# Engine assignment of the elementwise adds in the seven-product projection path (weight sums, output sums, residual add)

A Trainium2 kernel in Tile, reviewed for correctness before it was run.

## The reference

~~~python
import jax, jax.numpy as jnp
from jax import lax
import numpy as np
D_MODEL = 1024
BATCH = 1
SEQ = 512
DEPTH = 2
N_A = DEPTH // 2
N_B = DEPTH - N_A
N_HEADS = 16
HEAD_DIM = D_MODEL // N_HEADS
CONV_W = 3
D_FF = 2816
Q_BLOCK = 128
EPS = 1e-6
kernel_name = "yoco_shortconv_fox_hybrid"
def rmsnorm(x, g):
    xf = x.astype(jnp.float32)
    y = xf * lax.rsqrt(jnp.mean(xf * xf, axis=-1, keepdims=True) + EPS)
    return (y * g).astype(x.dtype)
def causal_dwconv(u, w):
    width = w.shape[0]
    s = u.shape[1]
    up = jnp.pad(u, ((0, 0), (width - 1, 0), (0, 0)))
    return sum(up[:, i:i + s] * w[i] for i in range(width))
def short_conv_mixer(xn, w_in, conv_w, w_out):
    proj = xn @ w_in
    b, c, h = jnp.split(proj, 3, axis=-1)
    u = causal_dwconv(c * h, conv_w)
    return (b * u) @ w_out
def conv_ffn(xn, w_up, conv_w, w_down):
    up = xn @ w_up
    a, g = jnp.split(up, 2, axis=-1)
    a = causal_dwconv(a, conv_w)
    return (jax.nn.silu(a) * g) @ w_down
def forgetting_attention(q, k, v, c):
    bsz, nh, s_len, hd = q.shape
    nb = s_len // Q_BLOCK
    scale = hd ** -0.5
    qb = q.reshape(bsz, nh, nb, Q_BLOCK, hd).transpose(2, 0, 1, 3, 4)
    cb = c.reshape(bsz, nh, nb, Q_BLOCK).transpose(2, 0, 1, 3)
    kpos = jnp.arange(s_len)
    def one_block(args):
        q_i, c_i, i = args
        s = jnp.einsum('bhqd,bhkd->bhqk', q_i, k, preferred_element_type=jnp.float32) * scale
        s = s + c_i[..., None] - c[:, :, None, :]
        qpos = i * Q_BLOCK + jnp.arange(Q_BLOCK)
        s = jnp.where(kpos[None, :] <= qpos[:, None], s, -jnp.inf)
        p = jax.nn.softmax(s, axis=-1)
        return jnp.einsum('bhqk,bhkd->bhqd', p.astype(v.dtype), v)
    o = lax.map(one_block, (qb, cb, jnp.arange(nb)))
    return o.transpose(1, 0, 3, 2, 4).reshape(bsz, s_len, nh * hd)
def setup_inputs(seed: int = 0) -> dict:
    key = jax.random.key(seed)
    ks = jax.random.split(key, 17)
    f32 = jnp.float32
    out_scale = (2 * DEPTH) ** -0.5
    def nrm(k, shape, scale):
        return jax.random.normal(k, shape, f32) * scale
    def gain(k, shape):
        return 1.0 + 0.02 * jax.random.normal(k, shape, f32)
    x = nrm(ks[0], (BATCH, SEQ, D_MODEL), 1.0)
    attn_norm = gain(ks[1], (DEPTH, D_MODEL))
    ffn_norm = gain(ks[2], (DEPTH, D_MODEL))
    a_w_in = nrm(ks[3], (N_A, D_MODEL, 3 * D_MODEL), D_MODEL ** -0.5)
    a_conv = nrm(ks[4], (N_A, CONV_W, D_MODEL), CONV_W ** -0.5)
    a_w_out = nrm(ks[5], (N_A, D_MODEL, D_MODEL), out_scale * D_MODEL ** -0.5)
    kv_norm = gain(ks[6], (D_MODEL,))
    w_kvf = jnp.concatenate([
        nrm(ks[7], (D_MODEL, 2 * D_MODEL), D_MODEL ** -0.5),
        nrm(ks[8], (D_MODEL, N_HEADS), 0.1 * D_MODEL ** -0.5),
    ], axis=1)
    b_f = jax.random.uniform(ks[9], (N_HEADS,), f32, 1.0, 6.0)
    k_norm = gain(ks[10], (HEAD_DIM,))
    b_w_qg = nrm(ks[11], (N_B, D_MODEL, 2 * D_MODEL), D_MODEL ** -0.5)
    q_norm = gain(ks[12], (N_B, HEAD_DIM))
    b_w_out = nrm(ks[13], (N_B, D_MODEL, D_MODEL), out_scale * D_MODEL ** -0.5)
    ffn_w_up = nrm(ks[14], (DEPTH, D_MODEL, 2 * D_FF), D_MODEL ** -0.5)
    ffn_conv = nrm(ks[15], (DEPTH, CONV_W, D_FF), CONV_W ** -0.5)
    ffn_w_down = nrm(ks[16], (DEPTH, D_FF, D_MODEL), out_scale * D_FF ** -0.5)
    return {"x": x, "attn_norm": attn_norm, "ffn_norm": ffn_norm,
            "a_w_in": a_w_in, "a_conv": a_conv, "a_w_out": a_w_out,
            "kv_norm": kv_norm, "w_kvf": w_kvf, "b_f": b_f, "k_norm": k_norm,
            "b_w_qg": b_w_qg, "q_norm": q_norm, "b_w_out": b_w_out,
            "ffn_w_up": ffn_w_up, "ffn_conv": ffn_conv, "ffn_w_down": ffn_w_down}
def reference(x, attn_norm, ffn_norm, a_w_in, a_conv, a_w_out, kv_norm, w_kvf, b_f,
              k_norm, b_w_qg, q_norm, b_w_out, ffn_w_up, ffn_conv, ffn_w_down):
    bsz, s_len, d = x.shape
    k = v = c = None
    for l in range(DEPTH):
        if l < N_A:
            xn = rmsnorm(x, attn_norm[l])
            x = x + short_conv_mixer(xn, a_w_in[l], a_conv[l], a_w_out[l])
        else:
            if l == N_A:
                h = rmsnorm(x, kv_norm)
                kvf = h @ w_kvf
                k_s = kvf[..., :d].reshape(bsz, s_len, N_HEADS, HEAD_DIM)
                v_s = kvf[..., d:2 * d].reshape(bsz, s_len, N_HEADS, HEAD_DIM)
                f_logit = (kvf[..., 2 * d:] + b_f).astype(jnp.float32)
                k = rmsnorm(k_s, k_norm).transpose(0, 2, 1, 3)
                v = v_s.transpose(0, 2, 1, 3)
                c = jnp.cumsum(jax.nn.log_sigmoid(f_logit), axis=1).transpose(0, 2, 1)
            j = l - N_A
            xn = rmsnorm(x, attn_norm[l])
            qg = xn @ b_w_qg[j]
            q = rmsnorm(qg[..., :d].reshape(bsz, s_len, N_HEADS, HEAD_DIM), q_norm[j])
            q = q.transpose(0, 2, 1, 3)
            o = forgetting_attention(q, k, v, c)
            o = o * jax.nn.sigmoid(qg[..., d:])
            x = x + o @ b_w_out[j]
        xn = rmsnorm(x, ffn_norm[l])
        x = x + conv_ffn(xn, ffn_w_up[l], ffn_conv[l], ffn_w_down[l])
    return x
_drawn_inputs = setup_inputs
def setup_inputs(seed=0):
    import zlib
    import numpy as np
    out = dict(_drawn_inputs(seed))
    spreads = {}
    factors = {'attn_norm': 3.323,
     'ffn_norm': 5.113,
     'kv_norm': 25.968,
     'k_norm': 24.21,
     'q_norm': 29.185}
    for name, (base, spread) in spreads.items():
        noise = np.random.default_rng([zlib.crc32(name.encode()), seed]).standard_normal(out[name].shape)
        drawn = base * np.exp(spread * noise) if base else spread * noise
        out[name] = __import__('jax').numpy.asarray(drawn.astype(out[name].dtype))
    for name, factor in factors.items():
        out[name] = (out[name] * factor).astype(out[name].dtype)
    return out
~~~

## The kernel before

This version passed the check below.

Parts that the change does not touch are left out, as marked.

~~~python
from contextlib import ExitStack, contextmanager
import concourse.bass as bass
import concourse.tile as tile
from concourse import mybir
from concourse._compat import with_exitstack
F32 = mybir.dt.float32
F32R = mybir.dt.float32r
BF16 = mybir.dt.bfloat16
AF = mybir.ActivationFunctionType
ALU = mybir.AluOpType
PSUM = bass.MemoryType.PSUM
DRAM = bass.MemoryType.DRAM
P = 128
T = 512
D = 1024
KT = D // P
HT = T // 2
H = 16
NP = H // 2
HD = 64
DFF = 2816
JT = DFF // P
NB = T // P
EPS = 1e-6
PG = {"mix": 0, "ffn0": 8, "kv": 16, "attn": 24, "ffn1": 32}
PC_A = 40
PC_F = (64, 64 + 66)
PC_QN = 196
PC_KN = 197
PC_BF = 198
NPAR = 208
C_ID = 0
C_MASK = 128
C_E = 256
C_ET = 384
NCST = 384 + 1024
@with_exitstack
def trunk(ctx: ExitStack, tc: tile.TileContext, x_t, a_in, a_out, up0, down0, wk, wv, wf, wqg, b_out,
          up1, down1, par, cst, out_t):
    nc = tc.nc
    const = ctx.enter_context(tc.tile_pool(name="const", bufs=1))
    misc = ctx.enter_context(tc.tile_pool(name="misc", bufs=8))
    small = ctx.enter_context(tc.tile_pool(name="small", bufs=3))
    normed_ = ctx.enter_context(tc.tile_pool(name="norm", bufs=16))
    raws_ = ctx.enter_context(tc.tile_pool(name="raw", bufs=4))
    banks = {n: ctx.enter_context(tc.tile_pool(name=n, bufs=b, space=PSUM))
             for n, b in (("mm", 2), ("st", 4), ("at", 2))}
    dram = ctx.enter_context(tc.tile_pool(name="dram", bufs=1, space=DRAM))
    pool = {}
    def stage(*sizes):
        pools = ExitStack()
        pool.clear()
        for name, bufs in sizes:
            if name.startswith("pad"):
                pools.enter_context(tc.tile_pool(name=name, bufs=1)).tile([P, bufs // 4], F32, tag=name,
                                                                          name=f"{name}_{len(pool)}_{len(sizes)}")
                continue
            pool[name] = pools.enter_context(tc.tile_pool(name=name, bufs=bufs))
        return pools
    count = [0]
    def new(pool, tag, shape, dtype, **kw):
        count[0] += 1
        return pool.tile(shape, dtype, tag=tag, name=f"{tag}_{count[0]}", **kw)
# ... lines 64 to 83 left out
    pr = const.tile([P, NPAR], F32, tag="pr", name="pr")
    cs = const.tile([P, C_ET], F32, tag="cs", name="cs")
    pools = stage(("g", 16), ("sum", 4), ("gl", 16), ("pad", 64), ("w", 12))
    x = [GL() for _ in range(KT)]
    ones = const.tile([P, P], F32R, tag="ones", name="ones")
# ... lines 89 to 92 left out
    one1 = const.tile([P, 16], F32, tag="one1", name="one1")
# ... lines 94 to 110 left out
        yield from parts(raw, D)
    def mac(ps, lh, rh, first, last):
        for h in range(2):
            f = slice(h * T // 2, (h + 1) * T // 2)
            go, end = first and h == 0, last and h == 1
            nc.tensor.matmul(ps[:, f], lhsT=lh[0], rhs=rh[0][:, f], start=go, stop=False, skip_group_check=True)
            nc.tensor.matmul(ps[:, f], lhsT=lh[0], rhs=rh[1][:, f], start=False, stop=False, skip_group_check=True)
            nc.tensor.matmul(ps[:, f], lhsT=lh[1], rhs=rh[0][:, f], start=False, stop=end, skip_group_check=True)
    class Line:
        def __init__(self, ahead, loads):
            self.units, self.loaded, self.ready = [], 0, 0
            self.cap, self.rawcap = ahead, loads
            self.pending = []
        def add(self, unit):
            unit.line, unit.at = self, len(self.units)
            self.units.append(unit)
            return unit
        def load_to(self, n):
            while self.loaded < min(n, len(self.units)):
                self.units[self.loaded].load()
                self.loaded += 1
        def use(self, unit, since=None):
            need, k = 0, (since or unit).at
            while k < len(self.units):
                need += self.units[k].size
                if need > self.cap and k > (since or unit).at + 1:
                    break
                k += 1
            self.load_to(k)
            while self.ready < k:
                self.pending.append(self.units[self.ready].prepare())
                next(self.pending[-1])
                self.ready += 1
            if unit.raws == 1 and k < len(self.units) and self.units[k].raws == 2:
                self.load_to(k + 1)
                self.units[k].add_up()
            need, n = 0, self.ready
            while n < len(self.units):
                need += self.units[n].raws
                if need > self.rawcap:
                    break
                n += 1
            self.load_to(n)
        def use_next(self, unit):
            if unit.at + 1 < len(self.units):
                self.use(self.units[unit.at + 1], unit)
        def step(self):
            next(self.pending[-1], None)
        def mid(self, hold=0):
            while len(self.pending) > hold:
                for _ in self.pending.pop(0):
                    pass
    class One:
        size, raws = 2, 1
        def __init__(self, src):
            self.src = src
        def load(self):
            self.raw = R()
            nc.sync.dma_start(out=self.raw, in_=self.src)
        def prepare(self):
            self.w = list(parts(self.raw, D))
            yield
    def gemm(unit, xs, hold=0):
        if unit.at >= unit.line.ready or not hold:
            unit.line.use(unit)
        unit.line.mid(hold)
        ps = mmps()
        for k, w in enumerate(unit.w):
            mac(ps, w, xs[k], k == 0, k == KT - 1)
        return ps
    def gemm2(units, xs, hold=1, between=None):
        for unit in units:
            unit.line.use(unit)
            unit.line.mid()
            if between is not None:
                between()
                between = None
        pss = [mmps() for _ in units]
        for ks in (range(KT - hold), range(KT - hold, KT)):
            for unit, ps in zip(units, pss):
                for k in ks:
                    mac(ps, unit.w[k], xs[k], k == 0, k == KT - 1)
        return pss
    def split(src, hi=None, lo=None, eng=None):
        hi = hi if hi is not None else G(F32R)
        lo = lo if lo is not None else GL(F32R)
        nc.scalar.copy(out=hi, in_=src)
        (eng or nc.vector).tensor_tensor(out=lo, in0=src, in1=hi.bitcast(F32), op=ALU.subtract)
        return hi, lo
    def scaled_split(src, gain, at=None):
        hi, lo = at or (G(F32R), G(F32R))
        chain["split"] = nc.scalar.activation(out=hi, in_=src, func=AF.Copy, scale=gain)
        chain["low"] = nc.vector.scalar_tensor_tensor(out=lo, in0=src, scalar=gain, in1=hi.bitcast(F32),
                                                      op0=ALU.mult, op1=ALU.subtract)
        return hi, lo
    chain = {}
    def ordered(ins, to):
        if to is not None:
            tc.add_manual_dep(ins.ins, to.ins.name,
                              mybir.DependencyInfo(mybir.DependencyClass.NoSync, mybir.DependencyReason.DATA),
                              reason="table set")
        return ins
    @contextmanager
    def in_order(*engines):
        traced = nc.cur_bb.bb.instructions
        n = len(traced)
        yield
        for eng in engines:
            own = [i for i in list(traced)[n:] if i.engine == eng.engine]
            for a, b in zip(own[:-1], own[1:]):
                tc.add_manual_dep(b, a.name, mybir.DependencyInfo(mybir.DependencyClass.NoSync,
                                                                  mybir.DependencyReason.DATA), reason="in order")
    def use_exp_ln():
        ins = nc.scalar.preload_act_table_set("natural_log_exp_and_others")
        chain["set"] = ordered(ins, chain.get("silu"))
    def act_el(**kw):
        chain["exp"] = ordered(nc.scalar.activation(**kw), chain["set"])
    def act_silu(**kw):
        chain["silu"] = ordered(nc.scalar.activation(**kw), chain.get("exp"))
    def rsqrt(out, v, n, tmp):
        a, b = tmp
        act_el(out=a[:n], in_=v[:n], func=AF.Ln)
        act_el(out=a[:n], in_=a[:n], func=AF.Exp, scale=-0.5)
        nc.scalar.activation(out=b[:n], in_=a[:n], func=AF.Square)
        nc.vector.scalar_tensor_tensor(out=b[:n], in0=v[:n], scalar=-0.5, in1=b[:n], op0=ALU.mult, op1=ALU.mult)
        nc.vector.scalar_tensor_tensor(out=out[:n], in0=b[:n], scalar=1.5, in1=a[:n], op0=ALU.add, op1=ALU.mult)
    class Norm:
        def __init__(self, gain):
            self.gain = PG[gain]
            self.acc = None
            self.xs = []
        def add(self, k):
            self.split(k)
            self.square(k)
        def split(self, k):
            g = self.gain + k
            self.xs.append(scaled_split(x[k], pr[:, g:g + 1], (N(), N())))
        def square(self, k, eng=None):
            sq = M()
            nc.scalar.activation(out=sq, in_=x[k], func=AF.Square)
            if self.acc is not None:
                (eng or nc.gpsimd).tensor_tensor(out=sq, in0=sq, in1=self.acc, op=ALU.add)
            self.acc = sq
        def fold(self):
            self.acc = split(self.acc, M(F32R), M(F32R))
        def finish(self):
            ps = bank("at")
            if not isinstance(self.acc, tuple):
                self.fold()
            hi, lo = self.acc
            nc.tensor.matmul(ps, lhsT=ones, rhs=hi, start=True, stop=False)
            nc.tensor.matmul(ps, lhsT=ones, rhs=lo, start=False, stop=True)
            v = new(const, "v1", [P, T], F32, bufs=1)
            r = new(const, "r", [P, T], F32, bufs=1)
            nc.vector.tensor_scalar(out=v, in0=ps, scalar1=1.0 / D, scalar2=EPS, op0=ALU.mult, op1=ALU.add)
            rsqrt(r, v, P, (M(), M()))
            return r, v
    def blocks(t, n=HT):
        return t.rearrange("p (a c) -> p a c", c=n)
    def operands(f, between=None):
        t, v = S(), blocks(f)
        tv = blocks(t)
        nc.vector.tensor_tensor(out=tv[:, 0:2], in0=v[:, 0:4:3], in1=v[:, 1:2].to_broadcast([P, 2, HT]),
                                op=ALU.subtract)
        for out, in0, in1 in ((2, tv[:, 1], v[:, 0]), (3, tv[:, 2], v[:, 2])):
            nc.vector.scalar_tensor_tensor(out=tv[:, out], in0=in0, scalar=-1.0, in1=in1, op0=ALU.mult, op1=ALU.subtract)
        ops = {}
        for names, src in (("13", v[:, 0:4:3]), ("57", tv[:, 0:2]), ("64", tv[:, 2:4])):
            hi, lo = G(F32R), GL(F32R)
            nc.scalar.copy(out=blocks(hi), in_=src)
            nc.vector.tensor_tensor(out=blocks(lo), in0=src, in1=blocks(hi).bitcast(F32), op=ALU.subtract)
            for h, n in enumerate(names):
                ops[n] = hi[:, h * HT:(h + 1) * HT], lo[:, h * HT:(h + 1) * HT]
            if between is not None and names == "57":
                between()
        g = G(F32R)
        nc.scalar.copy(out=g[:, 0:HT], in_=v[:, 2])
        nc.vector.tensor_tensor(out=g[:, HT:T], in0=v[:, 2], in1=g[:, 0:HT].bitcast(F32), op=ALU.subtract)
        ops["2"] = g[:, 0:HT], g[:, HT:T]
        return ops
    class Seven:
        size, raws = 7, 2
        def __init__(self, src, n):
            self.n, self.src = n, src
            self.b = n * P
        def load(self):
            b = self.b
            self.raw = R(), R()
            for h, r in enumerate(self.raw):
                nc.sync.dma_start(out=r[:, 0:2 * b], in_=self.src[:, 2 * h * b:2 * (h + 1) * b])
        done = None
        def add_up(self):
            if self.done is None:
                b, (r0, r1) = self.b, self.raw
                s, s2 = self.done = S(), S()
                nc.gpsimd.tensor_tensor(out=blocks(s[:, 0:2 * b], b), in0=blocks(r0[:, 0:2 * b], b),
                                        in1=blocks(r1[:, b:2 * b], b).to_broadcast([P, 2, b]), op=ALU.add)
                nc.gpsimd.tensor_tensor(out=s2[:, 0:b], in0=s[:, 0:b], in1=r0[:, b:2 * b], op=ALU.add)
                nc.gpsimd.tensor_tensor(out=s2[:, b:2 * b], in0=s2[:, 0:b], in1=r1[:, 0:b], op=ALU.add)
        def prepare(self):
            self.add_up()
            b, (r0, r1), (s, s2) = self.b, self.raw, self.done
            self.w = {}
            for names, raw in (("14", r0), ("75", s), ("63", s2), ("2", r1)):
                n = len(names) * b
                hi = W(F32R)
                lo = hi[:, n:2 * n] if len(names) == 1 else W(F32R)
                nc.scalar.copy(out=hi[:, 0:n], in_=raw[:, 0:n])
                nc.vector.tensor_tensor(out=lo[:, 0:n], in0=raw[:, 0:n], in1=hi[:, 0:n].bitcast(F32), op=ALU.subtract)
                for h, m in enumerate(names):
                    self.w[m] = hi[:, h * b:(h + 1) * b], lo[:, h * b:(h + 1) * b]
                if names in ("14", "75"):
                    yield
        def go(self, names, xs, ks):
            l, r = slice(0, HT), slice(HT, T)
            for m in names:
                ps = {"1": self.b0[:, l], "2": self.b0[:, l], "5": self.b0[:, r], "3": self.b0[:, r],
                      "7": self.b1[:, r], "4": self.b1[:, r], "6": self.b1[:, l]}[m]
                for p in ks:
                    c = slice(p * P, (p + 1) * P)
                    wh, wl = (z[:, c] for z in self.w[m])
                    xh, xl = xs[p][m]
                    nc.tensor.matmul(ps, lhsT=wh, rhs=xh, start=m in "17" and p == 0, stop=False, skip_group_check=True)
                    nc.tensor.matmul(ps, lhsT=wh, rhs=xl, start=False, stop=False, skip_group_check=True)
                    nc.tensor.matmul(ps, lhsT=wl, rhs=xh, start=False, stop=p == self.n - 1, skip_group_check=True)
        def begin(self):
            self.b0, self.b1 = mmps(), mmps()
        def early(self, names, xs, ks):
            for m in names:
                self.go(m, xs, ks)
                if self.n - 1 in ks and m in "56":
                    s = M()
                    nc.scalar.copy(out=s, in_=self.b0 if m == "5" else self.b1)
                    if m == "5":
                        self.v = s
                    else:
                        self.s = s
        def sums(self):
            nc.vector.tensor_tensor(out=self.v, in0=self.v, in1=self.s, op=ALU.add)
            nc.gpsimd.tensor_tensor(out=self.v[:, HT:T], in0=self.v[:, 0:HT], in1=self.v[:, HT:T], op=ALU.add)
        def late(self, names, xs):
            self.go(names, xs, range(self.n))
    def conv(src, col):
        y = M()
        nc.scalar.activation(out=y, in_=src, func=AF.Copy, scale=pr[:, col + 2:col + 3])
        nc.vector.scalar_tensor_tensor(out=y[:, 1:T], in0=src[:, 0:T - 1], scalar=pr[:, col + 1:col + 2],
                                       in1=y[:, 1:T], op0=ALU.mult, op1=ALU.add)
        nc.vector.scalar_tensor_tensor(out=y[:, 2:T], in0=src[:, 0:T - 2], scalar=pr[:, col:col + 1],
                                       in1=y[:, 2:T], op0=ALU.mult, op1=ALU.add)
        return y
    def back(m, src=None):
        t = new(misc, "ld", [P, T], F32, bufs=3)
        nc.sync.dma_start(out=t, in_=(src or xsp)[m])
        return t
    def project(src, hs, norm, pss):
        for m in range(KT):
            if m < len(pss):
                ps = pss[m]
            else:
                ps = gemm(src[m], hs)
            old = back(m)
            x[m] = G()
            nc.vector.tensor_tensor(out=x[m], in0=ps, in1=old, op=ALU.add)
            if norm is not None:
                norm.add(m)
            nc.sync.dma_start(out=xsp[m], in_=x[m])
    class Project:
        def __init__(self, line, src, n):
            self.n = n
            self.sevens = [line.add(Seven(z, n)) for z in src]
        def prefetch(self):
            line = self.sevens[0].line
            line.use(self.sevens[0])
            line.mid(len(line.pending) and line.ready == self.sevens[1].at + 1)
            if line.ready == self.sevens[1].at:
                line.use(self.sevens[1], self.sevens[0])
        def run(self, xs, norm, last=False, hold=False, old=None):
            n, sevens = self.n, self.sevens
            if hold:
                for sv, names in zip(sevens[:2], ("1576", "157")):
                    sv.begin()
                    sv.early(names, xs, range(n - 1))
                for sv, names in zip(sevens[:2], ("1576", "157")):
                    sv.early(names, xs, (n - 1,))
            for q, sv in enumerate(sevens):
                if hold and q < 2:
                    if q == 1:
                        sv.line.use_next(sv)
                        self.store(0, norm, last, (0,))
                        sv.early("6", xs, range(n))
                        self.store(0, norm, last, (1,))
                else:
                    if q == 0:
                        sv.line.use(sv)
                    sv.begin()
                    sv.early("15", xs, range(n))
                    sv.line.use_next(sv)
                    if q:
                        self.store(q - 1, norm, last, (0,))
                    sv.early("76", xs, range(n))
                    if sv.line.pending:
                        sv.line.step()
                    if q:
                        self.store(q - 1, norm, last, (1,))
                olds = [back(m, old) for m in (2 * q, 2 * q + 1)]
                sv.sums()
                nc.gpsimd.tensor_tensor(out=olds[0][:, HT:T], in0=olds[0][:, HT:T], in1=sv.v[:, 0:HT], op=ALU.add)
                sv.line.mid()
                sv.late("234", xs)
                self.end(q, sv, last, olds)
            self.store(q, norm, last)
        def end(self, q, sv, last, old):
            l, r = slice(0, HT), slice(HT, T)
            m0, m1 = 2 * q, 2 * q + 1
            for m in (m0, m1):
                x[m] = GL()
            o0, o1 = old
            nc.vector.tensor_tensor(out=x[m1], in0=o1, in1=sv.v, op=ALU.subtract)
            nc.vector.tensor_tensor(out=x[m1][:, l], in0=x[m1][:, l], in1=sv.b1[:, r], op=ALU.subtract)
            if last:
                nc.scalar.dma_start(out=out_t[m1], in_=x[m1])
            if last and q == KT // 2 - 1:
                for f, eng in ((r, nc.scalar), (l, nc.sync)):
                    nc.vector.tensor_tensor(out=x[m0][:, f], in0=sv.b0[:, f], in1=o0[:, f], op=ALU.add)
                    eng.dma_start(out=out_t[m0][:, f], in_=x[m0][:, f])
            else:
                nc.vector.tensor_tensor(out=x[m0], in0=sv.b0, in1=o0, op=ALU.add)
                if last:
                    nc.sync.dma_start(out=out_t[m0], in_=x[m0])
        def store(self, q, norm, last, which=(0, 1)):
            for m in (2 * q + z for z in which):
                if not last:
                    nc.sync.dma_start(out=xsp[m], in_=x[m])
                if norm is not None:
                    norm.add(m)
    def half(f, k):
        return f[:, (k % 2) * T:(k % 2 + 1) * T]
    def mixer(line, norm, nxt, first):
        tiles_ = {}
        for i, c in [(1, 0), (1, 1), (1, 2)] + [(i, c) for i in range(2, KT) for c in range(3)]:
            tiles_[i, c] = line.add(One(a_in[i, c]))
        out = Project(line, a_out, KT // 2)
        seq = ffn_line(line, up0, down0)
        bu = []
        for i in range(KT):
            ph, pc, pb = first if i == 0 else (None, None, None)
            if i == 1:
                ph = early
            elif i:
                ph = gemm(tiles_[i, 0], norm.xs)
            if i == 0:
                norm.fold()
                early = gemm(tiles_[1, 0], norm.xs)
                r, _ = norm.finish()
                r2 = M()
                nc.scalar.activation(out=r2, in_=r, func=AF.Square)
            hr = M()
            nc.vector.tensor_tensor(out=hr, in0=ph, in1=r2, op=ALU.mult)
            if pc is None:
                pc = gemm(tiles_[i, 1], norm.xs)
            if i == KT - 1:
                out.prefetch()
            ch = M()
            nc.vector.tensor_tensor(out=ch, in0=pc, in1=hr, op=ALU.mult)
            u = conv(ch, PC_A + 3 * i)
            nc.gpsimd.tensor_tensor(out=u, in0=u, in1=r, op=ALU.mult)
            if pb is None:
                pb = gemm(tiles_[i, 2], norm.xs, i == KT - 1)
            if i % 2 == 0:
                f = S()
            nc.vector.tensor_tensor(out=half(f, i), in0=pb, in1=u, op=ALU.mult)
            if i % 2:
                bu.append(operands(f, line.step if i == KT - 1 else None))
        out.run(bu, nxt, hold=True, old=x_t)
        return seq
    def ffn_line(line, up, down):
        seq, k0 = [], 0
        for j in range(JT):
            seq.append(("up", j, [line.add(One(up[j, c])) for c in range(2)]))
            if j in (6, 14, JT - 1):
                n = (j + 1) // 2 - k0
                seq.append(("down", j, Project(line, [z[:, 4 * k0 * P:4 * (k0 + n) * P] for z in down], n)))
                k0 += n
        return seq
    def ffn(seq, col, norm, nxt, last=False):
        r = None
        us, late = [], None
        for kind, j, w in seq:
            if kind == "down":
                if j < JT - 1:
                    w.run(us, None)
                    us = []
                else:
                    late()
                    w.run(us, nxt, last=last, hold=True)
                continue
            if late:
                late()
                late = None
            if j == 0:
                pa, pg = gemm2(w, norm.xs, between=norm.fold)
                r, _ = norm.finish()
            else:
                pa = gemm(w[0], norm.xs)
            if j == JT - 1:
                part = seq[-1][2]
                part.prefetch()
            a = M()
            nc.vector.tensor_tensor(out=a, in0=pa, in1=r, op=ALU.mult)
            y = conv(a, col + 3 * j)
            act_silu(out=y, in_=y, func=AF.Silu)
            if j > 0:
                pg = gemm(w[1], norm.xs, j == JT - 1)
            g = M()
            nc.vector.tensor_tensor(out=g, in0=pg, in1=r, op=ALU.mult)
            if j % 2 == 0:
                f = S()
            def late(g=g, y=y, j=j, f=f):
                end = j == JT - 1
                (nc.vector if end else nc.gpsimd).tensor_tensor(out=half(f, j), in0=g, in1=y, op=ALU.mult)
                if j % 2:
                    us.append(operands(f, part.sevens[0].line.step if end else None))
    def attention(norm, nxt_norm):
        xkv = norm.xs
        use_exp_ln()
        csp = dram.tile([H, T], F32, tag="csp", name="csp")
        et0 = G(F32R)
        et1 = G(F32R)
        etf = [M(), M()]
        E = const.tile([P, P], F32R, tag="E", name="E")
        identb = const.tile([P, P], BF16, tag="identb", name="identb")
        maskb = const.tile([P, P], BF16, tag="maskb", name="maskb")
        nc.vector.tensor_copy(out=E, in_=cs[:, C_E:C_E + P])
        nc.vector.tensor_copy(out=identb, in_=ident)
        nc.vector.tensor_copy(out=maskb, in_=cs[:, C_MASK:C_MASK + P])
        for q, (a, b) in enumerate(zip(etf, (et0, et1))):
            nc.sync.dma_start(out=a, in_=cst[:, C_ET + q * T:C_ET + (q + 1) * T])
            nc.vector.tensor_copy(out=b, in_=a)
        def ET(t):
            return (et0, et1)[t // 4][:, (t % 4) * P:(t % 4 + 1) * P]
        qg = const.tile([P, 16], F32, tag="qg", name="qg")[:, 0:1]
        nc.vector.tensor_scalar_mul(out=qg, in0=pr[:, PC_QN:PC_QN + 1], scalar1=HD ** -0.5)
        kg = pr[:, PC_KN:PC_KN + 1]
        wfr = M()
        nc.sync.dma_start(out=wfr[:, 0:KT * H], in_=wf)
        whl = G(F32R)[:, 0:KT * 48].rearrange("p (k c) -> p k c", c=48)
        nc.vector.memset(whl.bitcast(F32), 0.0)
        wfv = wfr[:, 0:KT * H].rearrange("p (k h) -> p k h", h=H)
        nc.vector.tensor_copy(out=whl[:, :, 0:H], in_=wfv)
        nc.vector.tensor_tensor(out=whl[:, :, 32:48], in0=wfv, in1=whl[:, :, 0:H].bitcast(F32), op=ALU.subtract)
        vs = [[] for _ in range(NB)]
        r = rt = None
        for half in range(2):
            pv = [bank(n) for n in (("mm", "mm", "st", "st"), ("st", "st", "mm", "mm"))[half]]
            for u in range(4):
                raw = R()
                nc.sync.dma_start(out=raw, in_=wv[half, u])
                w = []
                for c in (0, T):
                    hi = new(pool["whi"], "whi", [P, T], F32R)
                    lo = new(pool["wlo"], "wlo", [P, T], F32R)
                    nc.scalar.copy(out=hi, in_=raw[:, c:c + T])
                    nc.vector.tensor_tensor(out=lo, in0=raw[:, c:c + T], in1=hi.bitcast(F32), op=ALU.subtract)
                    w.append((hi, lo))
                def step(t, k2):
                    k = 2 * u + k2
                    q = slice(t * P, (t + 1) * P)
                    mac(pv[t], (xkv[k][0][:, q], xkv[k][1][:, q]), w[k2], k == 0, k == KT - 1)
                if u < 3:
                    for k2 in range(2):
                        for t in range(NB):
                            step(t, k2)
                    if half == 0 and u == 1:
                        r, v1 = norm.finish()
                    if half == 0 and u == 2:
                        rt = const.tile([P, 16], F32, tag="rt", name="rt")[:, 0:NB]
                        tp = bank("st")
                        for i in range(NB):
                            nc.tensor.transpose(out=tp[:, i * H:(i + 1) * H], in_=r[:H, i * P:(i + 1) * P],
                                                identity=ident[:H, :H])
                        nc.vector.tensor_copy(out=rt, in_=tp[:, 0:NB * H].rearrange("p (i h) -> p i h", h=H)[:, :, 0])
                else:
                    for t in range(NB):
                        for k2 in range(2):
                            step(t, k2)
            for t in range(NB):
                for e in range(2):
                    v = G(F32R)
                    vs[t].append(v)
                    v = v.rearrange("p (c s d) -> p c s d", s=2, d=HD)
                    src = pv[t][:, e * 256:e * 256 + 256].rearrange("p (c d) -> p c d", d=HD)
                    nc.scalar.activation(out=v[:, :, e], in_=src, func=AF.Copy, scale=rt[:, t:t + 1])
                    nc.vector.scalar_tensor_tensor(out=v[:, :, 1 - e], in0=src, scalar=rt[:, t:t + 1],
                                                   in1=v[:, :, e].bitcast(F32), op0=ALU.mult, op1=ALU.subtract)
        pf = bank("at")
        for k in range(KT):
            nc.tensor.matmul(pf[:48], lhsT=whl[:, k, :], rhs=xkv[k][0], start=k == 0, stop=False)
            nc.tensor.matmul(pf[:48], lhsT=whl[:, k, :], rhs=xkv[k][1], start=False, stop=k == KT - 1)
        z, a, b = M(), M(), M()
        nc.scalar.copy(out=z[:H], in_=pf[32:48])
        nc.vector.tensor_tensor(out=z[:H], in0=pf[:H], in1=z[:H], op=ALU.add)
        nc.vector.tensor_tensor(out=z[:H], in0=z[:H], in1=r[:H], op=ALU.mult)
        nc.vector.tensor_scalar_add(out=z[:H], in0=z[:H], scalar1=pr[:H, PC_BF:PC_BF + 1])
# ... lines 614 to 622 left out
        nc.vector.tensor_tensor(out=a[:H], in0=a[:H], in1=c[:H], op=ALU.mult)
        nc.vector.tensor_tensor(out=a[:H], in0=a[:H], in1=b[:H], op=ALU.add)
        nc.vector.tensor_tensor(out=z[:H], in0=z[:H], in1=a[:H], op=ALU.add)
        cc = M()
        nc.vector.tensor_tensor_scan(out=cc[:H], data0=z[:H], data1=z[:H], initial=0.0,
                                     op0=ALU.add, op1=ALU.bypass)
        nc.sync.dma_start(out=csp, in_=cc[:H])
        cq = const.tile([P, NB, H], F32, tag="cq", name="cq")
# ... lines 631 to 672 left out
        def raw_head(ps, at=None):
# ... lines 674 to 676 left out
            nc.scalar.activation(out=sq, in_=ps, func=AF.Square)
            return raw, split(sq, M(F32R), M(F32R), nc.gpsimd)
        def sums(pss, m, sq, first, last):
            nc.tensor.matmul(pss[:H], lhsT=E[:, m * H:(m + 1) * H], rhs=sq[0], start=first, stop=False)
# ... lines 681 to 686 left out
        def roots(pss, yy):
            v, a = M(), M()
            nc.vector.scalar_tensor_tensor(out=v[:H], in0=pss[:H], scalar=1.0 / HD, in1=ev, op0=ALU.mult, op1=ALU.add)
            y = M()
            rsqrt(y, v, H, (a, M()))
            nc.vector.tensor_copy(out=yy[:H], in_=y[:H])
            nc.vector.tensor_tensor(out=yy[32:48], in0=y[:H], in1=yy[:H].bitcast(F32), op=ALU.subtract)
        def normed(raw, yy, t, gain, eng=None):
# ... lines 695 to 697 left out
            nc.vector.scalar_tensor_tensor(out=k, in0=raw, scalar=gain, in1=ps, op0=ALU.mult, op1=ALU.mult)
            return split(k, eng=eng or nc.gpsimd)
        kraw, qraw, qsq, sgs = {}, {}, {}, {}
        pss = bank("at")
# ... lines 702 to 743 left out
        class Pair:
# ... lines 745 to 765 left out
            def scores(self, i):
# ... lines 767 to 774 left out
                for e in range(2):
                    nc.tensor.matmul(pss[e][:, q], lhsT=identb, rhs=maskb, start=False, stop=True)
                    nc.vector.tensor_tensor_reduce(out=self.at(e, i), in0=pss[e][:, 0:w], in1=self.nck[e][:, 0:w],
                                                   op0=ALU.add, op1=ALU.max, scale=1.0, scalar=-3.0e38,
                                                   accum_out=self.mx[:, e, i:i + 1])
            def softmax(self, i):
                cqt = cq[:, i, 2 * self.t:2 * self.t + 2]
                mx, bb, sm = (z[:, :, i] for z in (self.mx, self.bb, self.sm))
                nc.vector.tensor_tensor(out=mx, in0=mx, in1=cqt, op=ALU.add)
                nc.vector.tensor_tensor(out=bb, in0=cqt, in1=mx, op=ALU.subtract)
                for e in range(2):
# ... lines 786 to 788 left out
                for e in range(2):
                    s = self.at(e, i)
                    nc.gpsimd.tensor_scalar(out=s, in0=s, scalar1=sm[:, e:e + 1], scalar2=1.0,
                                            op0=ALU.mult, op1=ALU.mult)
            def transposed(self, cols):
# ... lines 794 to 807 left out
            def gate(self):
# ... lines 809 to 811 left out
                for e in range(2):
                    nc.vector.tensor_tensor(out=o[rows[e]], in0=self.po[e][rows[e]], in1=o[rows[e]], op=ALU.add)
                nc.gpsimd.tensor_tensor(out=o, in0=o, in1=sgs[self.t], op=ALU.mult)
                gated = split(o, eng=nc.gpsimd if self.t < NP - 2 else nc.vector)
                if self.t < NP - 1:
                    later(1, lambda: og.append(gated))
# ... lines 818 to 899 left out
        line = Line(8, 2)
        project([line.add(One(z)) if m >= len(kept) else None for m, z in enumerate(b_out)], og, nxt_norm, kept)
    use_exp_ln()
    xsp = dram.tile([KT, P, T], F32, tag="xsp", name="xsp")
# ... lines 904 to 920 left out
    for k in range(3, KT):
        load_x(k)
    nc.gpsimd.dma_start(out=cs, in_=cst[:, 0:C_ET])
    ws = [[], [], []]
    def split_w(i):
# ... lines 926 to 928 left out
    with in_order(nc.scalar, nc.vector):
        for k in range(KT):
            n1.split(k)
            for i in range(3):
                if k in (0, 2):
                    split_w(i)
                mac(first[i], ws[i][k], n1.xs[k], k == 0, k == KT - 1)
    pinned = nc.scalar, nc.vector, nc.gpsimd
    n2 = Norm("ffn0")
    line = Line(12, 4)
# ... lines 939 to 952 left out
def kernel(**inputs):
# ... lines 954 to 1008 left out
    args = [nc.dram_tensor(k, arrays[k].shape, F32, kind="ExternalInput").ap() for k in order]
    args.append(nc.dram_tensor("out_t", (KT, P, T), F32, kind="ExternalOutput").ap())
# ... lines 1011 to 1016 left out
~~~

## The change

The seven-product block scheme needs sums of weight blocks before its splits, and sums of product blocks and residuals after its matmuls. These float32 adds ran on GpSimd; the change issues all five on VectorE, which is faster for two-input elementwise work. Operands, shapes, tile pools and arithmetic stay as they were. The aim is to shorten the wait for prepared weights and for the residual sum.

~~~diff
--- before.py
+++ after.py
@@ -302,12 +302,12 @@
         def add_up(self):
             if self.done is None:
                 b, (r0, r1) = self.b, self.raw
                 s, s2 = self.done = S(), S()
-                nc.gpsimd.tensor_tensor(out=blocks(s[:, 0:2 * b], b), in0=blocks(r0[:, 0:2 * b], b),
+                nc.vector.tensor_tensor(out=blocks(s[:, 0:2 * b], b), in0=blocks(r0[:, 0:2 * b], b),
                                         in1=blocks(r1[:, b:2 * b], b).to_broadcast([P, 2, b]), op=ALU.add)
-                nc.gpsimd.tensor_tensor(out=s2[:, 0:b], in0=s[:, 0:b], in1=r0[:, b:2 * b], op=ALU.add)
-                nc.gpsimd.tensor_tensor(out=s2[:, b:2 * b], in0=s2[:, 0:b], in1=r1[:, 0:b], op=ALU.add)
+                nc.vector.tensor_tensor(out=s2[:, 0:b], in0=s[:, 0:b], in1=r0[:, b:2 * b], op=ALU.add)
+                nc.vector.tensor_tensor(out=s2[:, b:2 * b], in0=s2[:, 0:b], in1=r1[:, 0:b], op=ALU.add)
         def prepare(self):
             self.add_up()
             b, (r0, r1), (s, s2) = self.b, self.raw, self.done
             self.w = {}
@@ -346,9 +346,9 @@
                     else:
                         self.s = s
         def sums(self):
             nc.vector.tensor_tensor(out=self.v, in0=self.v, in1=self.s, op=ALU.add)
-            nc.gpsimd.tensor_tensor(out=self.v[:, HT:T], in0=self.v[:, 0:HT], in1=self.v[:, HT:T], op=ALU.add)
+            nc.vector.tensor_tensor(out=self.v[:, HT:T], in0=self.v[:, 0:HT], in1=self.v[:, HT:T], op=ALU.add)
         def late(self, names, xs):
             self.go(names, xs, range(self.n))
     def conv(src, col):
         y = M()
@@ -413,9 +413,9 @@
                     if q:
                         self.store(q - 1, norm, last, (1,))
                 olds = [back(m, old) for m in (2 * q, 2 * q + 1)]
                 sv.sums()
-                nc.gpsimd.tensor_tensor(out=olds[0][:, HT:T], in0=olds[0][:, HT:T], in1=sv.v[:, 0:HT], op=ALU.add)
+                nc.vector.tensor_tensor(out=olds[0][:, HT:T], in0=olds[0][:, HT:T], in1=sv.v[:, 0:HT], op=ALU.add)
                 sv.line.mid()
                 sv.late("234", xs)
                 self.end(q, sv, last, olds)
             self.store(q, norm, last)
~~~

## The check

The check is the build for the chip, then a run in the instruction-level simulator with its race detector on. The run must end, and the outputs must be finite and agree with the reference within bounds. The ways it can end:

A. it passes
B. a data race: two accesses to the same memory (SBUF, PSUM or DRAM) that nothing orders, a PSUM bank conflict among them
C. a semaphore race: a wait that different increments can meet, or an increment or clear that is not ordered with a wait and can change what the wait sees
D. deadlock or hang: instructions wait on each other for ever, whether the build finds the cycle, the simulator stops, or the run times out
E. NaN or inf turns up in an output or on the way
F. wrong values: finite, but they differ from the reference by more than the check allows
G. a read of memory that was never written or still holds another tile's data, or an access out of bounds
H. the build refuses the kernel: no space, an operand or instruction that the hardware rules do not allow, or a check of the builder such as low-precision accumulation
I. the chip stops the program with an error

## The review, before the run

**Operands and numerics.** All five adds are float32 `tensor_tensor` on SBUF tiles that start at partition 0. The Trainium skill's VectorE page warns about two SBUF inputs in different quadrants, and that does not arise here. The `to_broadcast` input has the same form as the one VectorE already runs in `operands`. The in-place adds read and write identical ranges. The arithmetic is unchanged, so wrong values and NaN are unlikely.

**Races and PSUM.** Tile derives the waits from tile accesses, and no semaphore is written by hand. None of the moved adds touches PSUM. `sums` reads `self.v` and `self.s`, which are SBUF copies made by ScalarE. `olds` comes from `back`, a DMA that Tile tracks, with three `ld` buffers for two live tiles.

**Slots against engine order (least trusted).** `in_order` chains every instruction of an engine to the one before it. `pinned = nc.scalar, nc.vector, nc.gpsimd` stands just before the `Line(12, 4)` that feeds the mixer. The lines that use `pinned` are left out, but its place suggests that it covers the mixer and the FFN. Under that pin, a VectorE instruction waiting for a slot holds back every later VectorE instruction. The question is therefore whether `add_up` can wait for a slot that only later VectorE work frees.

The `sum` pool has 4 slots. `f` and `t` in the mixer and in `operands`, and `s, s2` in `add_up`, all draw from it through `S()`.

The mixer's line holds 21 `One` units (0 to 20), then the `a_out` `Seven` units from 21. The cap is 12, a `One` has size 2 and a `Seven` has size 7.

- At i=6, `use(15)` counts 15 to 20 as 12 and stops at k=21. `self.units[k].add_up()` then writes s21 and s2_21. The slots of f1 and t1 are already free by then.
- It is read only by `operands(f3)` at the end of i=7.
- At i=7, `use(18)` needs 6 + 7 = 13, so k stays 21.
- At i=7, `use(19)` counts 2 + 2 + 7 = 11, and the next `Seven` makes 18, so k=22. `prepare` of unit 21 runs only to the first yield, after "14". Then `add_up()` of unit 22 is traced.

At that point s21, s2_21 and f3 are live. s22 takes the fourth slot. The second add writes `s2[:, 0:b]`, which needs a fifth.

What could free a slot:

- s21 waits for the "75" split, whose `nc.vector.tensor_tensor(out=lo...)` is traced in `unit.line.mid(hold)`, after `use` returns.
- s2_21 waits for the "63" split, which comes later still.
- f3 waits for `operands(f3)`, also VectorE work at the end of i=7.
- s22 is itself read by the blocked add and by unit 22's later split.

Every candidate needs VectorE work that the pin places behind the blocked add. This is a closed cycle.

Before the change the same add waited on GpSimd. VectorE and ScalarE went on to the "75" split, freed s21, and GpSimd resumed. Nothing in that split needs GpSimd work behind the blocked add. The pool was sufficient only because the add sat on a different in-order engine.

The pattern recurs in the FFN at j=21, where the half-filled `f` from j=20 is live while two `Seven` units hold sums. The sevens inside `Project.run` fit, because `mid()` finishes one unit before the next `add_up`.

**W and raw slots.** The seven's `W` tiles wait on PE consumption of the earlier `One` units. Raw tiles peak at 4, which matches `raws_`. Neither is changed.

**Build rules.** No tile grew and there is no new operand type, so neither space nor an instruction rule should cause a refusal. The scheduler should report the slot cycle as a deadlock during the build.

The remaining doubt is whether the hidden lines pin VectorE over the mixer. If they do not, the scheduler could place the split first and the version would pass.

Chances: A 11%, B 1%, C 1%, D 83%, E 0.5%, F 1%, G 1%, H 1%, I 0.5%.

Forecast: D

## The result

The version deadlocked.

~~~text
DeadlockException: Deadlock detected!
Tile ld_259_1949 (needed by I-1950, InstDMACopy from kernel.py::363) is waiting for a slot of tag 'ld' of pool 'misc' (bufs=3); all of that tag's slots are held by ld_238_1850, ld_239_1852, ld_258_1947.
Tile sum_205_1600 (needed by I-1602, InstTensorTensor from kernel.py::308) is waiting for a slot of tag 'sum' of pool 'sum' (bufs=4); all of that tag's slots are held by sum_189_1377, sum_190_1378, sum_199_1542, sum_204_1599.
Tile raw_207_1605 (needed by I-1607, InstDMACopy from kernel.py::300) is waiting for a slot of tag 'raw' of pool 'raw' (bufs=4); all of that tag's slots are held by raw_172_1241, raw_191_1382, raw_192_1383, raw_206_1604.
If the tiles on a line above must be live at the same time, raise bufs= for their tag or give some of them another tag.
  line 1011, in kernel: with tile.TileContext(nc) as tc:
~~~

## Why

**What waits.** The first hunk begins at line 302, so line 308 is the second add of `add_up`: `nc.vector.tensor_tensor(out=s2[:, 0:b], in0=s[:, 0:b], in1=r0[:, b:2 * b], op=ALU.add)`. It makes the first write to `sum_205`. All four `sum` slots are taken.

**Which trip.** Tile names carry a running count. From 189 on the printed code reproduces it, taking each call of `S`, `M`, `R`, `W` and `mmps` (definitions left out) as one tile. Units are numbered as in the review: `One` 0 to 20, then the `a_out` sevens from 21.
- At i=6, `use` of unit 15 ends with k=21, and `add_up` of unit 21 takes 189 and 190. The load of unit 22 takes raws 191 and 192.
- Three `mmps` tiles with `hr`, `ch` and `y` take 193 to 198. `f = S()` is 199.
- At i=7, the first gemm and `hr` take 200 and 201. In the second gemm, `use` of unit 19 gives k=22. Unit 21's "14" split takes 202 and 203, and the generator yields.
- Then `self.units[k].add_up()` for unit 22 takes 204 and 205.

The holders are therefore unit 21's `s` and `s2`, the half-filled `f`, and unit 22's `s`. The waiter is unit 22's `s2`. All four holders come earlier in code order.

**What would free a slot.**
- 189 needs the "75" split and 190 the "63" split. Both are traced in `unit.line.mid(hold)`, after `use` returns.
- 199 needs `operands(f, ...)` at the end of i=7.
- 204 is read by the blocked add itself.

Each release needs a VectorE instruction that follows the blocked add in code. With VectorE held to program order, none can issue. I-1601 to I-1603 are the three adds, and the next VectorE instruction in code is the "75" subtract that would release 189.

Before the change the blocked add sat on GpSimd. VectorE could run that subtract, 189 came free, and GpSimd continued. By this trace, that is why four slots were enough.

**The other two lines follow from the first.**
- `raw_207` is the second raw of unit 23, loaded at the end of the same `use`. Its holders are unit 21's `r1` (172), unit 22's pair and unit 23's first raw. `r1` is released by unit 21's "2" split, whose subtract is also behind the blocked add.
- `ld_259` is the second residual tile of q=1 in `run`. It waits on 238 and 239 (q=0) and 258 (q=1). Their readers are much later VectorE work.

Neither tag needs more slots on this evidence.

**Repair.** None is shown. The smallest the evidence supports is to put the two `s2` adds of `add_up` back on `nc.gpsimd` (not run). Restoring only line 308 would not do: the third add reads what it writes, so VectorE would still stop before the "75" subtract. The add into `s` may stay on VectorE as far as this cycle goes, since 204 did get its slot. Restoring all three adds is closest to the version that passed. By this trace either form removes this cycle rather than silencing the check; neither was run.

The changes in `sums` and the `olds[0]` add write in place, claim no new slot and play no part in this cycle.

A fifth `sum` slot, or tracing `add_up` after the pending unit is drained, might also work. Neither was run, and whether space allows a fifth slot is not shown.

**Not settled.** The lines that apply `pinned` are left out. That VectorE is kept in order over the mixer is inferred from `pinned = nc.scalar, nc.vector, nc.gpsimd` and from the deadlock: without such an order the split could have gone first. Whether the FFN's last trip would deadlock as well is not shown.

## On a chip

No program reaches the chip, because the build stops here. If the same order were emitted with the same slot waits, VectorE would wait on work queued behind it in its own queue; the Trainium skill's TensorE page calls that queue strict FIFO, and its hang-debugging page lists unsatisfiable waits as a cause of hangs. That is an inference, not run.

## The review in hindsight

The forecast was right, for the right reason. The deciding step was to trace `use(19)` at i=7 to k=22 and list what was live there: s21, s2_21, f3 and s22, with s2_22 as the fifth. The tool names exactly these: 189, 190, 199, 204 and the waiting 205. The review also saw that every release lay behind the blocked add on the same engine, and why GpSimd had hidden this.

One side remark was wrong: "Raw tiles peak at 4, which matches `raws_`." `use` counts raws only from `self.ready` on. Unit 21 already counts as ready after its first yield, yet its `r1` is still needed by the "2" split. With units 22 and 23 loaded, five raws are asked for, and `raw_207` waits. That the wait cannot end is a consequence of the VectorE cycle, so the remark did not affect the forecast.

## What to carry to other kernels

When an instruction moves to another engine, check which tiles it writes first and whether it can wait there for a slot. Then list every holder of that tag and the engines of all the readers that each holder still waits for. If all slots are held, every release needs work later in code on the engine that now waits, and that engine is kept in program order, the slots deadlock even though no tile, shape or buffer count changed. A generator that yields halfway can leave tiles live that a ready counter no longer counts.
